# A change to a kernel

A Trainium2 kernel in Tile for eight cores. Each change is traced through the code before it is run; then its result is given, and at the end why.

## The inputs

From the reference program:

~~~python
D_MODEL = 2048
BATCH = 1
SEQ = 512
DEPTH = 1
MIX_WIDTH = D_MODEL
CONV_CH = MIX_WIDTH // 2
CONV_GROUPS = 8
CONV_K = 31
GDN_HEAD_DIM = 128
GDN_V_HEADS = (MIX_WIDTH // 2) // GDN_HEAD_DIM
GDN_QK_HEADS = GDN_V_HEADS // 2
GDN_K_WIDTH = GDN_QK_HEADS * GDN_HEAD_DIM
GDN_V_WIDTH = GDN_V_HEADS * GDN_HEAD_DIM
SHORT_CONV_K = 4
CHUNK = 64
D_FF = ((8 * D_MODEL // 3 + 255) // 256) * 256
FFN_CONV_K = 3
EPS = 1e-6
IN_WIDTH = 2 * CONV_CH + 2 * GDN_K_WIDTH + 2 * GDN_V_WIDTH + 2 * GDN_V_HEADS
kernel_name = "hymba_style_conformer_conv_gated_deltanet_convffn"
_drawn_inputs = setup_float32
def setup_float32(seed: int = 0) -> dict:
    key = jax.random.key(0)
    ks = jax.random.split(key, 24)
    L = DEPTH
    def nrm(k, shape, scale):
        return jax.random.normal(k, shape, jnp.float32) * scale
    dt = jnp.exp(jax.random.uniform(ks[10], (L, GDN_V_HEADS), jnp.float32,
                                    np.log(1e-3).astype(np.float32), np.log(1e-1).astype(np.float32)))
    return {
        "x": nrm(ks[0], (BATCH, SEQ, D_MODEL), 1.0),
        "mix_norm_g": 1.0 + nrm(ks[1], (L, D_MODEL), 0.02),
        "w_in": nrm(ks[2], (L, D_MODEL, IN_WIDTH), D_MODEL ** -0.5),
        "conv_dw_w": nrm(ks[3], (L, CONV_K, CONV_CH), CONV_K ** -0.5),
        "conv_dw_b": nrm(ks[4], (L, CONV_CH), 0.02),
        "conv_ln_g": 1.0 + nrm(ks[5], (L, CONV_CH), 0.02),
        "conv_ln_b": nrm(ks[6], (L, CONV_CH), 0.02),
        "conv_pw_w": nrm(ks[7], (L, CONV_CH, CONV_CH), CONV_CH ** -0.5),
        "conv_pw_b": nrm(ks[8], (L, CONV_CH), 0.02),
        "gdn_conv_w": nrm(ks[9], (L, SHORT_CONV_K, 2 * GDN_K_WIDTH + GDN_V_WIDTH), SHORT_CONV_K ** -0.5),
        "gdn_a_log": jnp.log(jax.random.uniform(ks[11], (L, GDN_V_HEADS), jnp.float32, 1.0, 16.0)),
        "gdn_dt_bias": dt + jnp.log(-jnp.expm1(-dt)),
        "gdn_norm_g": 1.0 + nrm(ks[12], (L, GDN_HEAD_DIM), 0.02),
        "w_out": nrm(ks[13], (L, MIX_WIDTH, D_MODEL), MIX_WIDTH ** -0.5),
        "ffn_norm_g": 1.0 + nrm(ks[14], (L, D_MODEL), 0.02),
        "w_up": nrm(ks[15], (L, D_MODEL, 2 * D_FF), D_MODEL ** -0.5),
        "ffn_conv_w": nrm(ks[16], (L, FFN_CONV_K, D_FF), FFN_CONV_K ** -0.5),
        "ffn_conv_b": nrm(ks[17], (L, D_FF), 0.02),
        "w_down": nrm(ks[18], (L, D_FF, D_MODEL), D_FF ** -0.5),
        "final_norm_g": 1.0 + nrm(ks[19], (D_MODEL,), 0.02),
    }
def setup_float32(seed=0):
    import zlib
    import numpy as np
    out = dict(_drawn_inputs(seed))
    spreads = {}
    factors = {'mix_norm_g': 3.407,
     'conv_dw_b': 19.443,
     'conv_ln_g': 44.416,
     'conv_ln_b': 52.816,
     'conv_pw_b': 35.264,
     'gdn_norm_g': 7.378,
     'ffn_norm_g': 11.71,
     'ffn_conv_b': 16.857,
     'final_norm_g': 8.491}
    for name, (base, spread) in spreads.items():
        noise = np.random.default_rng([zlib.crc32(name.encode()), seed]).standard_normal(out[name].shape)
        drawn = base * np.exp(spread * noise) if base else spread * noise
        out[name] = __import__('jax').numpy.asarray(drawn.astype(out[name].dtype))
    for name, factor in factors.items():
        out[name] = (out[name] * factor).astype(out[name].dtype)
    return out
def setup_inputs():
    return {k: jnp.asarray(v).astype(jnp.bfloat16) for k, v in setup_float32(0).items()}
~~~

## The kernel

This version passes the check below. Parts that the changes do not touch are left out, as marked.

~~~python
from concourse import mybir
import concourse.bass as bass
BF = mybir.dt.bfloat16
F32 = mybir.dt.float32
I32 = mybir.dt.int32
ALU = mybir.AluOpType
ACTF = mybir.ActivationFunctionType
GRP = [list(range(8))]
EPS = 1e-6
AX8 = ("core_a", "core_b", "hbm")
def input_shard_spec():
    return {
        "ffn_norm_g": (None, AX8),
        "conv_dw_w": (None, None, AX8),
        "conv_dw_b": (None, AX8),
        "conv_ln_g": (None, AX8),
        "conv_ln_b": (None, AX8),
        "conv_pw_w": (None, None, AX8),
        "conv_pw_b": (None, AX8),
        "w_out": (None, None, AX8),
        "ffn_conv_w": (None, None, AX8),
        "ffn_conv_b": (None, AX8),
        "w_down": (None, AX8, None),
    }
def kernel(tc, ins, outs):
    nc = tc.nc
    out = outs[0]
    PE, DVE, ACT, POOL, SP = nc.tensor, nc.vector, nc.scalar, nc.gpsimd, nc.sync
    with tc.sbuf_pool(name="keep", bufs=1) as kp, tc.psum_pool(name="ps", bufs=1) as pp:
        mix_cm = tc.sbuf_pool(name="mix", bufs=1)
        mp = mix_cm.__enter__()
        def T(shape, dt=BF, name=None, pool=None, tag=None, bufs=None):
            kw = {}
            if tag is not None:
                kw["tag"] = tag
            if bufs is not None:
                kw["bufs"] = bufs
            return (pool or mp).tile(shape, dt, name=name, **kw)
        def PS(shape, dt=F32, name=None, tag="ps", bufs=4):
            return pp.tile(shape, dt, name=name, tag=tag, bufs=bufs)
        def sync_dep(inst, on, why):
            tc.add_manual_dep(inst.ins, on.ins.name, mybir.DependencyInfo(mybir.DependencyClass.Sync, mybir.DependencyReason.DATA),
                              reason=why)
# ... lines 44 to 59 left out
        def xs(t, c):
            return x2[c // 2][:, t, c % 2, :]
        def ld_w(dst, off, rows=slice(0, 2048)):
            return SP.dma_start(out=dst, in_=win[rows, off].rearrange("(k p) c -> p k c", p=128))
        def rsqrt(dst, src, scale):
            n = dst.shape[0]
            ACT.activation(dst, src, ACTF.Ln, scale=scale, bias=epst[0:n])
            ACT.activation(dst, dst, ACTF.Exp, scale=-0.5)
        xg = T([128, 16, 512], name="xg")
        ss = T([128, 4, 4], F32, name="ss")
        with tc.manual_schedule():
# ... lines 71 to 129 left out
            tmpm = T([128, 4, 128], name="tmpm", tag="A1")
            def lm(ls):
                for l in ls:
                    DVE.tensor_scalar(tmpm[:, l % 4, :], yl[:], float(1 << l), -1.0, ALU.is_ge, ALU.mult)
                for l in ls:
                    DVE.scalar_tensor_tensor(lmask[:, l, :], yl[:], float(2 << l), tmpm[:, l % 4, :], ALU.is_lt, ALU.mult)
# ... lines 136 to 148 left out
            def row_rstd():
                DVE.tensor_reduce(sst[:], ss[:], mybir.AxisListType.X, ALU.add)
                rsqrt(rst[:], sst[:], 1.0 / 2048)
                for c in range(4):
                    DVE.tensor_scalar(dgt[:, c, :], identf[:], rst[:, c:c + 1], None, ALU.mult)
            def row_bcast():
                for c in range(4):
                    PE.matmul(psr[:, c * 128:(c + 1) * 128], onesf[:], dgt[:, c, :], start=True, stop=True)
# ... lines 157 to 159 left out
            for c in range(4):
# ... lines 161 to 184 left out
                if c == 1:
# ... lines 186 to 189 left out
                    for i in range(4):
                        DVE.tensor_scalar(dgs[:, i, :], identb[:], prmA[:, i:i + 1], None, ALU.mult)
                if c == 2:
                    pstc = PS([128, 31], BF, name="pstc")
                    PE.transpose(pstc[:], prmc[:], identb[0:31, 0:31])
                    prmC = T([128, 31], F32, name="prmC")
                    ACT.copy(prmC[:], pstc[:])
            row_bcast()
            for i in range(4, 8):
                DVE.tensor_scalar(dgs[:, i, :], identb[:], prmA[:, i:i + 1], None, ALU.mult)
            dgw = T([128, 31, 128], name="dgw", tag="x0")
            for i in range(31):
                POOL.tensor_scalar(dgw[:, i, :], cmat[:], prmC[:, i:i + 1], None, ALU.mult)
        wvz = T([128, 16, 2, 128], name="wvz", tag="w2")
        ld_w(wvz[:, :, 0, :], bass.ds(pid * 128 + 3072, 128))
        ld_w(wvz[:, :, 1, :], bass.ds(pid * 128 + 4096, 128))
        wpw = T([128, 8, 128], name="wpw")
        SP.dma_start(out=wpw[:], in_=ins["conv_pw_w"][0].rearrange("(k p) c -> p k c", p=128))
        xr = T([128, 4, 256], name="xr")
        SP.dma_start(out=xr[:], in_=ins["x"][0, :, bass.ds(pid * 256, 256)].rearrange("(t p) c -> p t c", p=128))
        wo = T([128, 16, 256], name="wo", tag="w1")
        chain = [SP.dma_start(out=wo[:, 8 * i:8 * i + 8], in_=ins["w_out"][0, 1024 * i:1024 * i + 1024, :].rearrange(
            "(k p) c -> p k c", p=128)) for i in range(2)]
        POOL.memset(prm3[:], 0.0)
        SP.dma_start(out=prm3[0:2, :], in_=ins["ffn_norm_g"][0].rearrange("(r c) -> r c", c=128))
        for w in range(3):
            SP.dma_start(out=prm3[2 + 5 * w:7 + 5 * w, :],
                         in_=ins["ffn_conv_w"][0, w, 0:640].rearrange("(r c) -> r c", c=128))
        SP.dma_start(out=prm3[17:22, :], in_=ins["ffn_conv_b"][0, 0:640].rearrange("(r c) -> r c", c=128))
        SP.dma_start(out=prm3[22:25, 0:64], in_=ins["ffn_conv_w"][0, :, 640:704])
        SP.dma_start(out=prm3[25:26, 0:64], in_=ins["ffn_conv_b"][:, 640:704])
        g8 = T([8, 256], name="g8")
        SP.dma_start(out=g8[:], in_=ins["final_norm_g"][:].rearrange("(q f) -> q f", q=8))
        wup = T([128, 16, 2, 704], name="wup", pool=kp)
        wupt = T([128, 16, 2, 64], name="wupt", pool=kp)
        for k in range(0, 16, 2):
            rows = slice(k * 128, (k + 2) * 128)
            for s in range(2):
                d = SP.dma_start(out=wup[:, k:k + 2, s, :],
                                 in_=ins["w_up"][0, rows, bass.ds(pid * 704 + 5632 * s, 704)].rearrange(
                                     "(k p) c -> p k c", p=128))
                sync_dep(d, chain[-2], "few loads in flight, so that exchanges do not queue behind them")
                chain.append(d)
        ENG = {mybir.EngineType.PE, mybir.EngineType.Activation, mybir.EngineType.DVE}
        man = tc.manual_schedule(engines=ENG)
        man.__enter__()
        def clampy(src, nm, n=512):
            y = T([128, n], name=f"y{nm}", tag="YC", bufs=2)
            DVE.tensor_scalar(y[:], src, -43.0, None, ALU.max)
            return y
        def sig1(y, nm, n=512):
            e = T([128, n], F32, name=f"e{nm}", tag="f32", bufs=5)
            ACT.activation(e[:], y[:], ACTF.Exp, scale=-1.0)
            return e
        def sig2(e):
            ACT.activation(e[:], e[:], ACTF.Ln, bias=1.0)
        def sig3(e, nm, n=512):
            g = T([128, n], name=f"g{nm}", tag="SG", bufs=2)
            ACT.activation(g[:], e[:], ACTF.Exp, scale=-1.0)
            return g
        def sigm(y, nm, n=512):
            e = sig1(y, nm, n)
            sig2(e)
            return sig3(e, nm, n)
        def scaled(psrc, nm):
            buf = T([128, 515], name=f"cb{nm}")
            DVE.memset(buf[:, 0:3], 0.0)
            DVE.tensor_tensor(buf[:, 3:515], psrc[:], rsb[:], ALU.mult)
            return buf
        def short_conv(buf, d0, nm, t0=0, n=512):
            pc = PS([128, n], name=f"pc{nm}")
            for j in range(4):
                PE.matmul(pc[:], dgs[:, d0 + j, :], buf[:, t0 + j:t0 + j + n], start=(j == 0), stop=(j == 3))
            return pc
        class Proj:
            def __init__(self, w, s, nm):
                self.w, self.s, self.nm, self.p = w, s, nm, None
            def go(self, k0, k1):
                if self.p is None:
                    self.p = PS([128, 512], name=f"pj{self.nm}", tag="acc", bufs=3)
                for k in range(k0, k1):
                    PE.matmul(self.p[:], self.w[:, k, self.s, :], xg[:, k, :], start=(k == 0), stop=(k == 15))
        pg, pa = Proj(wag, 1, "g"), Proj(wag, 0, "a")
        pv, pz = Proj(wvz, 0, "v"), Proj(wvz, 1, "z")
# ... lines 274 to 308 left out
        lnb = T([128, 4], F32, name="lnb")
# ... lines 310 to 314 left out
        pgr = PS([128, 4, 128], name="pgr", tag="acc", bufs=3)
# ... lines 316 to 318 left out
        gc = T([128, 4], F32, name="gc")
# ... lines 320 to 323 left out
        dif = T([128, 4, 128], F32, name="dif", tag="f32", bufs=5)
        for h in range(2):
# ... lines 326 to 333 left out
            pnk.append(t_)
            pg.go(10 + 3 * h, 13 + 3 * h)
            if h == 0:
                DVE.tensor_tensor(dif[:], pgr[:], gc[:].unsqueeze(2).to_broadcast([128, 4, 128]), ALU.subtract)
        lnb4 = lnb[:].unsqueeze(2).to_broadcast([128, 4, 128])
        dmx = T([128, 4, 128], F32, name="dmx", tag="f32", bufs=5)
        DVE.scalar_tensor_tensor(dmx[:], dif[:], 0.0, lnb4, ALU.max, ALU.subtract)
        for h in range(2):
            t_ = T([128, 256], F32, name=f"rk{h}", tag="f32", bufs=5)
            ACT.activation(t_[:], pnk[h][:], ACTF.Ln, bias=epst[:])
            rk.append(t_)
        for h in range(2):
            ACT.activation(rk[h][:], rk[h][:], ACTF.Exp, scale=-0.5)
        for h in range(2):
            DVE.scalar_tensor_tensor(kn[:, 2 * h:2 * h + 2, :].rearrange("p c f -> p (c f)"), sk[h][:], 1.0, rk[h][:], ALU.mult, ALU.mult)
        dB = T([128, 4, 128], name="dB")
        ACT.activation(dB[:], dmx[:], ACTF.Exp, scale=-1.0)
        pa.go(0, 2)
        pkk = PS([128, 4, 128], name="pkk")
        lb = T([128, 4, 128], name="lb")
        nl = T([128, 7, 4, 128], name="nl", tag="x1")
        idb2 = identb[:].unsqueeze(1).to_broadcast([128, 2, 128])
        ptt = PS([128, 4, 128], BF, name="ptt")
        tn = [T([128, 2, 128], name=f"tn0{h}", tag=f"tn{h}", bufs=2) for h in range(2)]
        tt = [T([128, 2, 128], name=f"tt0{h}", tag=f"tt{h}", bufs=2) for h in range(2)]
        def level_mask(l, h):
            cs = slice(2 * h, 2 * h + 2)
            DVE.tensor_tensor(nl[:, l, cs], lb[:, cs], lmask[:, l, :].unsqueeze(1).to_broadcast([128, 2, 128]), ALU.mult)
        for h in range(2):
            cs = slice(2 * h, 2 * h + 2)
            for c in (2 * h, 2 * h + 1):
                PE.matmul(pkk[:, c, :], kn[:, c, :], kn[:, c, :], start=True, stop=True)
            pa.go(2 + 2 * h, 4 + 2 * h)
            DVE.tensor_tensor(lb[:, cs], pkk[:, cs], dB[:, cs], ALU.mult)
            level_mask(0, h)
            DVE.tensor_tensor(tn[h][:], nl[:, 0, cs], idb2, ALU.add)
        for h in range(2):
            cs = slice(2 * h, 2 * h + 2)
            for c in range(2):
                PE.transpose(ptt[:, 2 * h + c, :], tn[h][:, c, :], identb[:])
            pa.go(6 + 2 * h, 8 + 2 * h)
            ACT.copy(tt[h][:], ptt[:, cs])
            level_mask(1, h)
        lm((4, 5, 6))
        for i in range(8, 12):
            DVE.tensor_scalar(dgs[:, i, :], identb[:], prmA[:, i:i + 1], None, ALU.mult)
        ag = T([128, 512], name="ag", tag="A2")
        DVE.tensor_tensor(ag[:], pg.p[:], rsb[:], ALU.mult)
        eag = sig1(clampy(ag[:], "a"), "a")
        fac = T([128, 4, 4], F32, name="fac")
        DVE.tensor_copy(fac[:, 0, :], lnb[:])
        DVE.tensor_tensor(fac[:, 1, :], lnb[:], gc[:], ALU.add)
        DVE.tensor_copy(fac[:, 3, :], pgr[:, :, 127])
        DVE.tensor_tensor(fac[:, 2, :], fac[:, 3, :], gc[:], ALU.subtract)
        fill = []
        def later(fn, cost=0.0):
            fill.append((cost, fn))
        def F(us):
            while fill and us > 0:
                cost, fn = fill.pop(0)
                fn()
                us -= cost
            while fill and fill[0][0] == 0.0:
                fill.pop(0)[1]()
        def mm(pj, k0, k1):
            for k in range(k0, k1):
                later(lambda k=k: pj.go(k, k + 1), 0.263)
        V = {}
        def conv_in():
            sig2(eag)
            th = sig3(eag, "a")
            av = T([128, 512], name="av", tag="A1")
            DVE.tensor_tensor(av[:], pa.p[:], rsb[:], ALU.mult)
            ub = T([128, 542], name="ub")
            DVE.memset(ub[:, 0:30], 0.0)
            DVE.tensor_tensor(ub[:, 30:542], th[:], av[:], ALU.mult)
            V["ub"] = ub
        def gate_factors():
            ef = T([128, 4, 4], F32, name="ef")
            ACT.activation(ef[:], fac[:], ACTF.Exp)
            eg = T([128, 4, 128], name="eg")
            ACT.activation(eg[:], pgr[:], ACTF.Exp)
            dmn = T([128, 4, 128], F32, name="dmn", tag="f32", bufs=5)
            DVE.tensor_scalar(dmn[:], dif[:], 0.0, None, ALU.min)
            dT = T([128, 4, 128], name="dT")
            ACT.activation(dT[:], dmn[:], ACTF.Exp)
            DVE.tensor_tensor(dT[:], dT[:], minc[:].unsqueeze(1).to_broadcast([128, 4, 128]), ALU.mult)
            V.update(ef=ef, eg=eg, dT=dT)
        prm = T([128, 5], F32, name="prm")
        cb = T([128, 1], F32, name="cb")
        def col(i):
            return prm[:, i:i + 1]
        def conv_par():
            pstb = PS([128, 5], BF, name="pstb")
            PE.transpose(pstb[:], prmb[:], identb[0:5, 0:5])
            DVE.tensor_copy(prm[:], pstb[:])
            dwb = T([128, 1], name="dwb")
            DVE.tensor_copy(dwb[:], pstb[:, 0:1])
            V["dwb"] = dwb
        def conv_par2():
            dwb = V["dwb"]
            pcb = PS([128, 1], name="pcb")
            PE.matmul(pcb[:], cmat[:], dwb[:], start=True, stop=True)
            DVE.tensor_copy(cb[:], pcb[:])
        pus = {}
        def conv_mm(h, j):
            if j == 0:
                pus[h] = PS([128, 256], name=f"pu{h}", tag="acc", bufs=3)
            PE.matmul(pus[h][:], dgw[:, j, :], V["ub"][:, j + 256 * h:j + 256 * h + 256], start=(j == 0), stop=(j == 30))
        def gather(dst, src, stream, pat="R p f -> S p R f"):
            with tc.collective(replica_groups=GRP, shared_outs=[dst], sems=1, stream=stream) as cc:
                inc = cc.remote_dma_broadcast_einops(dst, src, remote_sem=cc.sems[0], repeat=pat)
                cc.wait_inc(cc.sems[0], inc, acquire=[dst])
        uall = T([128, 8, 512], name="uall", tag="w0")
        aall = T([128, 8, 512], name="aall", tag="x0")
        oall = T([128, 8, 512], name="oall", tag="x1")
        def tail(h):
            W = {}
            def s1():
                W["sq"] = T([128, 256], name=f"sqc{h}", tag="SQ", bufs=2)
                ACT.activation(W["sq"][:], pus[h][:], ACTF.Square, bias=cb[:])
            def s2():
                pvr = PS([128, 256], name=f"pvr{h}")
                PE.matmul(pvr[:], onesm[:], W["sq"][:], start=True, stop=True)
                W["rl"] = T([128, 256], F32, name=f"rl{h}", tag="f32", bufs=5)
                rsqrt(W["rl"][:], pvr[:], 1.0)
            def s3():
                un = T([128, 256], F32, name=f"un{h}", tag="f32", bufs=5)
                DVE.scalar_tensor_tensor(un[:], pus[h][:], cb[:], W["rl"][:], ALU.add, ALU.mult)
                DVE.tensor_scalar(un[:], un[:], col(1), col(2), ALU.mult, ALU.add)
                W["un"] = un
                W["y"] = clampy(un[:], f"u{h}", 256)
            def s4():
                W["g"] = sigm(W["y"], f"u{h}", 256)
            def s5():
                um = T([128, 256], name=f"umine{h}")
                DVE.tensor_tensor(um[:], W["un"][:], W["g"][:], ALU.mult)
                gather(uall[:, :, h * 256:(h + 1) * 256], um[:], f"u{h}")
            return s1, s2, s3, s4, s5
        def pointwise(h):
            tk = slice(h * 256, (h + 1) * 256)
            pp_ = PS([128, 256], name=f"pp{h}", tag="acc", bufs=3)
            for k in range(8):
                PE.matmul(pp_[:], wpw[:, k, :], uall[:, k, tk], start=(k == 0), stop=(k == 7))
            am = T([128, 256], name=f"amine{h}")
            ACT.activation(am[:], pp_[:], ACTF.Identity, bias=col(3))
            gather(aall[:, :, tk], am[:], f"a{h}")
        def kt():
            pkt = PS([128, 4, 128], BF, name="pkt")
            for c in range(4):
                PE.transpose(pkt[:, c, :], kn[:, c, :], identb[:])
            kT = T([128, 4, 128], name="kT", tag="YC", bufs=2)
            ACT.copy(kT[:], pkt[:])
            V["kbg"] = T([128, 4, 128], name="kbg")
            V["kd"] = T([128, 4, 128], name="kd")
            for c in range(4):
                DVE.tensor_scalar(V["kbg"][:, c, :], kT[:, c, :], V["ef"][:, 1, c:c + 1], None, ALU.mult)
            for c in range(4):
                DVE.tensor_scalar(V["kd"][:, c, :], kT[:, c, :], V["ef"][:, 2, c:c + 1], None, ALU.mult)
        def v1():
            V["vb0"] = scaled(pv.p, "v")
        def v2():
            V["pcv"] = short_conv(V["vb0"], 8, "v")
            V["yv"] = clampy(V["pcv"][:], "v")
        def v3():
            g = sigm(V["yv"], "v")
            V["vs"] = T([128, 512], name="sv")
            DVE.tensor_tensor(V["vs"][:], V["pcv"][:], g[:], ALU.mult)
        def v4():
            pvt = PS([128, 4, 128], BF, name="pvt")
            for c in range(4):
                PE.transpose(pvt[:, c, :], V["vs"][:, c * 128:(c + 1) * 128], identb[:])
            V["vb"] = T([128, 4, 128], name="vb")
            for c in range(4):
                DVE.tensor_scalar(V["vb"][:, c, :], pvt[:, c, :], V["ef"][:, 0, c:c + 1], None, ALU.mult)
        def q2():
            V["pcq"] = short_conv(qb, 4, "q")
            V["yq"] = clampy(V["pcq"][:], "q")
        def q3():
            g = sigm(V["yq"], "q")
            V["qs"] = T([128, 512], name="sq")
            DVE.tensor_tensor(V["qs"][:], V["pcq"][:], g[:], ALU.mult)
            V["sqq"] = T([128, 512], name="sqq", tag="SQ", bufs=2)
            DVE.tensor_tensor(V["sqq"][:], V["qs"][:], V["qs"][:], ALU.mult)
        def q4():
            pn = PS([128, 512], name="pnq")
            PE.matmul(pn[:], onesb[:, 0:128], V["sqq"][:], start=True, stop=True)
            r = T([128, 512], F32, name="rq", tag="f32", bufs=5)
            rsqrt(r[:], pn[:], 1.0)
            V["qn"] = T([128, 4, 128], name="qn")
            DVE.scalar_tensor_tensor(V["qn"][:].rearrange("p c f -> p (c f)"), V["qs"][:], 128.0 ** -0.5, r[:], ALU.mult, ALU.mult)
        def q5():
            pqk = PS([128, 4, 128], name="pqk")
            for c in range(4):
                PE.matmul(pqk[:, c, :], kn[:, c, :], V["qn"][:, c, :], start=True, stop=True)
            V["qk"] = T([128, 4, 128], name="qk")
            DVE.tensor_tensor(V["qk"][:], pqk[:], V["dT"][:], ALU.mult)
            V["qg"] = T([128, 4, 128], name="qg")
            DVE.tensor_tensor(V["qg"][:], V["qn"][:], V["eg"][:], ALU.mult)
        zs = T([128, 512], name="zs")
        def z1():
            V["zz"] = T([128, 512], name="zz", tag="A2")
            DVE.tensor_tensor(V["zz"][:], pz.p[:], rsb[:], ALU.mult)
            V["yz"] = clampy(V["zz"][:], "z")
        def z2():
            DVE.tensor_tensor(zs[:], V["zz"][:], sigm(V["yz"], "z")[:], ALU.mult)
        t0, t1 = tail(0), tail(1)
        def cm(h, j0, j1):
            for j in range(j0, j1):
                later(lambda j=j: conv_mm(h, j), 0.131)
        prf = T([128, 26], F32, name="prf", pool=kp)
        gfin = T([128, 256], name="gfin", pool=kp)
        bsum = T([128, 128], F32, name="bsum", pool=kp)
        def ffn_par():
            pst3 = PS([128, 26], BF, name="pst3")
            PE.transpose(pst3[:], prm3[:], identb[0:26, 0:26])
            DVE.tensor_copy(prf[:], pst3[:])
            selq = T([128, 128], name="selq")
            xm = T([128, 128], I32, name="xm")
            DVE.tensor_scalar(xm[:], ii[:], 7, None, ALU.bitwise_and)
            DVE.tensor_tensor(selq[:], xm[:], jj[:], ALU.is_equal)
            pgf = PS([128, 256], name="pgf")
            PE.matmul(pgf[:], selq[0:8, :], g8[:], start=True, stop=True)
            ACT.copy(gfin[:], pgf[:])
            DVE.tensor_scalar(bsum[:], xo[:], 8.0, None, ALU.is_lt)
        x1g, ssr, xres, p1s, xbs = [], [], [], [], []
        def wo_a(h, m, k0, k1):
            if m == 0 and k0 == 0:
                p1s.append(PS([128, 2, 256], name=f"p1{h}", tag="acc", bufs=3))
            p1, tk = p1s[h], slice(h * 256, (h + 1) * 256)
            if k0 == 0:
                for t in range(2):
                    PE.matmul(p1[:, m, t * 128:(t + 1) * 128], xr[:, 2 * h + t, m * 128:(m + 1) * 128], identb[:],
                              start=(m == 0 and t == 0), stop=False, skip_group_check=True)
            for k in range(k0, k1):
                PE.matmul(p1[:, m, :], wo[:, k, m * 128:(m + 1) * 128], aall[:, k, tk], start=False, stop=False,
                          skip_group_check=True)
        def wo_o(h):
            p1, tk = p1s[h], slice(h * 256, (h + 1) * 256)
            for m in range(2):
                for k in range(8):
                    PE.matmul(p1[:, m, :], wo[:, 8 + k, m * 128:(m + 1) * 128], oall[:, k, tk], start=False,
                              stop=(k == 7), skip_group_check=True)
            xb = T([128, 2, 256], name=f"xb{h}", pool=kp)
            xgm = T([128, 2, 256], name=f"xgm{h}", pool=kp)
            sqx = T([128, 2, 256], name=f"sqx{h}", tag="SQ", bufs=2)
            for m in range(2):
                DVE.tensor_copy(xb[:, m, :], p1[:, m, :])
            for m in range(2):
                DVE.tensor_scalar(xgm[:, m, :], xb[:, m, :], prf[:, m:m + 1], None, ALU.mult)
            ACT.activation(sqx[:], xb[:], ACTF.Square)
            xbs.append(xb)
            pss = PS([1, 256], name=f"pss{h}")
            ssm = T([1, 256], F32, name=f"ssm{h}", pool=kp)
            xgh = T([128, 8, 512], name=f"xgh{h}", pool=kp)
            ssh = T([8, 256], F32, name=f"ssh{h}", pool=kp)
            x1g.append(xgh)
            ssr.append(ssh)
            def rest():
                for m in range(2):
                    PE.matmul(pss[:], onesb[:, 0:1], sqx[:, m, :], start=(m == 0), stop=(m == 1))
                DVE.tensor_copy(ssm[:], pss[:])
                with tc.collective(replica_groups=GRP, shared_outs=[xgh[:], ssh[:]], sems=1, stream=f"x{h}") as cc:
                    inc = cc.remote_dma_broadcast_einops(xgh[:], xgm[:].rearrange("p m t -> p (m t)"), remote_sem=cc.sems[0],
                                                         repeat="R p f -> S p R f")
                    inc += cc.remote_dma_broadcast_einops(ssh[:], ssm[:], remote_sem=cc.sems[0], repeat="R p t -> S (R p) t")
                    cc.wait_inc(cc.sems[0], inc, acquire=[xgh[:], ssh[:]])
            return rest
        later(q2, 1.05)
        mm(pa, 10, 16)
        later(conv_in)
        mm(pv, 0, 2)
        later(q3)
        mm(pv, 2, 4)
        later(conv_par, 0.1)
        later(gate_factors)
        mm(pv, 4, 8)
        later(conv_par2, 0.05)
        cm(0, 0, 15)
        later(q4, 0.27)
        cm(0, 15, 31)
        later(t0[0])
        cm(1, 0, 6)
        later(t0[1], 0.13)
        cm(1, 6, 14)
        later(t0[2])
        later(kt, 0.27)
        cm(1, 14, 20)
        later(t0[3])
        cm(1, 20, 31)
        later(t0[4])
        later(t1[0])
        mm(pv, 8, 10)
        later(t1[1], 0.13)
        mm(pv, 10, 14)
        later(t1[2])
        mm(pv, 14, 16)
        later(t1[3])
        later(v1)
        later(q5, 0.27)
        mm(pz, 0, 4)
        later(t1[4])
        later(v2, 1.05)
        mm(pz, 4, 10)
        later(v3)
        mm(pz, 10, 16)
        later(z1)
        later(lambda: pointwise(0), 1.05)
        later(v4, 0.27)
        later(ffn_par, 0.3)
        for l in range(1, 7):
            m2, tn2, tt2 = [], [], []
            for h in range(2):
                pm = PS([128, 2, 128], name=f"pm{l}{h}")
                for c in range(2):
                    PE.matmul(pm[:, c, :], nl[:, l, 2 * h + c, :], tt[h][:, c, :], start=True, stop=True)
                m = T([128, 2, 128], name=f"m2{l}{h}", tag=f"m2{h}", bufs=2)
                (DVE.tensor_copy if h == 0 else ACT.copy)(m[:], pm[:])
                m2.append(m)
            if l < 6:
# ... lines 654 to 656 left out
            for h in range(2):
                p = PS([128, 2, 128], name=f"pt{l}{h}")
                for c in range(2):
                    PE.matmul(p[:, c, :], tn[h][:, c, :], m2[h][:, c, :], start=True, stop=False)
                    PE.matmul(p[:, c, :], identb[:], tt[h][:, c, :], start=False, stop=True)
                t_ = T([128, 2, 128], name=f"tt{l}{h}", tag=f"tt{h}", bufs=2)
                ACT.copy(t_[:], p[:])
                tt2.append(t_)
                if l < 6:
# ... lines 666 to 668 left out
                    t_ = T([128, 2, 128], name=f"tn{l}{h}", tag=f"tn{h}", bufs=2)
                    DVE.tensor_tensor(t_[:], p[:], tn[h][:], ALU.add)
                    tn2.append(t_)
            F(0.6)
            tt = tt2
            tn = tn2
        def tts(c):
            return tt[c // 2][:, c % 2, :]
        F(1000.0)
        ef, kbg, kd, vb, qk, qg = (V[n] for n in ("ef", "kbg", "kd", "vb", "qk", "qg"))
        pu2 = PS([128, 4, 128], name="pu2")
        for c in range(4):
            PE.matmul(pu2[:, c, :], tts(c), vb[:, c, :], start=True, stop=True)
        uu = T([128, 4, 128], name="uu")
        ACT.copy(uu[:], pu2[:])
        pw_ = PS([128, 4, 128], name="pw_")
        for c in range(4):
            PE.matmul(pw_[:, c, :], tts(c), kbg[:, c, :], start=True, stop=True)
        wt = T([128, 4, 128], name="wt")
        DVE.tensor_copy(wt[:], pw_[:])
        pwT = PS([128, 4, 128], name="pwT")
        for c in range(4):
            PE.matmul(pwT[:, c, :], kbg[:, c, :], tts(c), start=True, stop=True)
        pointwise(1)
        nwT = T([128, 4, 128], name="nwT")
        ACT.activation(nwT[:], pwT[:], ACTF.Copy, scale=-1.0)
        pA = PS([128, 3, 128], name="pA")
        for c in range(1, 3):
            PE.matmul(pA[:, c, :], wt[:, c, :], kd[:, c, :], start=True, stop=True)
        aT = T([128, 3, 128], name="aT")
        for c in range(1, 3):
            DVE.scalar_tensor_tensor(aT[:, c, :], identf[:], ef[:, 3, c:c + 1], pA[:, c, :], ALU.mult, ALU.subtract)
        st = T([128, 4, 128], name="st")
        pvn = [PS([128, 2, 128], name=f"pvn{h}") for h in range(2)]
        po = [PS([128, 2, 128], name=f"po{h}") for h in range(2)]
        vn = [T([128, 2, 128], name=f"vn{h}") for h in range(2)]
        def vnew(c):
            PE.matmul(pvn[c // 2][:, c % 2, :], tts(c), vb[:, c, :], start=True, stop=(c == 0))
            if c > 0:
                PE.matmul(pvn[c // 2][:, c % 2, :], nwT[:, c, :], st[:, c, :], start=False, stop=True)
        def outp(c):
            PE.matmul(po[c // 2][:, c % 2, :], vn[c // 2][:, c % 2, :], qk[:, c, :], start=True, stop=(c == 0))
            if c > 0:
                PE.matmul(po[c // 2][:, c % 2, :], st[:, c, :], qg[:, c, :], start=False, stop=True)
        O = [{}, {}]
        def norm1(h):
            osq = T([128, 256], name=f"osq{h}", tag="SQ", bufs=2)
            ACT.activation(osq[:], po[h][:].rearrange("p c f -> p (c f)"), ACTF.Square)
            pos = PS([128, 256], name=f"pos{h}")
            PE.matmul(pos[:], onesm[:], osq[:], start=True, stop=True)
            ro = T([128, 256], F32, name=f"ro{h}", tag="f32", bufs=5)
            rsqrt(ro[:], pos[:], 1.0)
            O[h]["ro"] = ro
        def norm2(h):
            tk = slice(h * 256, (h + 1) * 256)
            rz = T([128, 256], F32, name=f"rz{h}", tag="f32", bufs=5)
            DVE.scalar_tensor_tensor(rz[:], O[h]["ro"][:], col(4), zs[:, tk], ALU.mult, ALU.mult)
            om = T([128, 256], name=f"omine{h}")
            DVE.tensor_tensor(om[:], po[h][:].rearrange("p c f -> p (c f)"), rz[:], ALU.mult)
            gather(oall[:, :, tk], om[:], f"o{h}")
        for c in range(3):
            pS = PS([128, 128], name=f"pS{c}")
            PE.matmul(pS[:], kd[:, c, :], uu[:, c, :], start=True, stop=(c == 0))
            if c > 0:
                PE.matmul(pS[:], aT[:, c, :], st[:, c, :], start=False, stop=True)
            DVE.tensor_copy(st[:, c + 1, :], pS[:])
            if c == 0:
                vnew(0)
                wo_a(0, 0, 0, 4)
            if c == 1:
                vnew(1)
                ACT.copy(vn[0][:], pvn[0][:])
                wo_a(0, 0, 4, 8)
        outp(0)
        outp(1)
        vnew(2)
        vnew(3)
        ACT.copy(vn[1][:], pvn[1][:])
        wo_a(0, 1, 0, 6)
        norm1(0)
        outp(2)
        outp(3)
        z2()
        norm2(0)
        norm1(1)
        wo_a(0, 1, 6, 8)
        norm2(1)
        wo_a(1, 0, 0, 8)
        rest0 = wo_o(0)
        wo_a(1, 1, 0, 8)
        rest0()
        wo_o(1)()
        man.__exit__(None, None, None)
        mix_cm.__exit__(None, None, None)
        late_cm = tc.sbuf_pool(name="late", bufs=1, reuse_waits="tile")
# ... lines 764 to 769 left out
        def rstd2(h):
            pr2 = PS([128, 256], name=f"pr2{h}")
            PE.matmul(pr2[:], onesf[0:8, :], ssr[h][:], start=True, stop=True)
            r2 = T([128, 256], F32, name=f"r2{h}", pool=lp)
            rsqrt(r2[:], pr2[:], 1.0 / 2048)
            rs2.append(r2)
        def up(h, m):
            M = 128 if m < 5 else 64
            gu = gus[m]
            o = h * 256
            def xk(k):
                return x1g[h][:, k // 2, (k % 2) * 256:(k % 2 + 1) * 256]
            if m < 5:
                pgu = PS([128, 2, 256], name=f"pgu{h}{m}", tag="acc", bufs=3)
                for s in range(2):
                    for k in range(16):
                        PE.matmul(pgu[:, s, :], wup[:, k, s, m * 128:m * 128 + 128], xk(k),
                                  start=(k == 0), stop=(k == 15), skip_group_check=True)
                if m == 0:
                    rstd2(h)
                DVE.tensor_tensor(gu[:, :, 2 + o:258 + o], pgu[:], rs2[h][:].unsqueeze(1).to_broadcast([128, 2, 256]), ALU.mult)
            else:
                pgu = PS([128, 256], name=f"pgu{h}{m}", tag="acc", bufs=3)
                for k in range(16):
                    PE.matmul(pgu[:], wupt[:, k].rearrange("p s f -> p (s f)"), xk(k), start=(k == 0), stop=(k == 15))
                for s in range(2):
                    ps_ = slice(64 * s, 64 * s + 64)
                    DVE.tensor_tensor(gu[0:64, s, 2 + o:258 + o], pgu[ps_, :], rs2[h][ps_, :], ALU.mult)
            if m < 5:
                ws = [prf[0:M, 2 + 5 * w + m:3 + 5 * w + m] for w in range(3)]
                bb = prf[0:M, 17 + m:18 + m]
            else:
                ws = [prf[0:M, 22 + w:23 + w] for w in range(3)]
                bb = prf[0:M, 25:26]
            c1 = T([128, 256], name=f"c1{h}{m}", pool=lp, tag="c1", bufs=2)
            c2 = T([128, 256], name=f"c2{h}{m}", pool=lp, tag="c2", bufs=2)
            DVE.tensor_scalar(c1[0:M], gu[0:M, 0, o:o + 256], ws[0], bb, ALU.mult, ALU.add)
            DVE.scalar_tensor_tensor(c2[0:M], gu[0:M, 0, o + 1:o + 257], ws[1], c1[0:M], ALU.mult, ALU.add)
            c3 = T([128, 256], name=f"c3{h}{m}", pool=lp, tag="c3", bufs=2)
            DVE.scalar_tensor_tensor(c3[0:M], gu[0:M, 0, o + 2:o + 258], ws[2], c2[0:M], ALU.mult, ALU.add)
            e = T([128, 256], F32, name=f"fe{h}{m}", pool=lp, tag="fe", bufs=2)
            c5 = T([128, 256], name=f"c5{h}{m}", pool=lp, tag="c5", bufs=2)
            DVE.tensor_scalar(c5[0:M], c3[0:M], -43.0, None, ALU.max)
            ACT.activation(e[0:M], c5[0:M], ACTF.Exp, scale=-1.0)
            ACT.activation(e[0:M], e[0:M], ACTF.Ln, bias=1.0)
            sl = T([128, 256], name=f"sl{h}{m}", pool=lp, tag="sl", bufs=2)
            ACT.activation(sl[0:M], e[0:M], ACTF.Exp, scale=-1.0)
            c4 = T([128, 256], name=f"c4{h}{m}", pool=lp, tag="c4", bufs=2)
            DVE.tensor_tensor(c4[0:M], c3[0:M], gu[0:M, 1, 2 + o:258 + o], ALU.mult)
            DVE.tensor_tensor(act[0:M, m, o:o + 256], sl[0:M], c4[0:M], ALU.mult)
        def down(t):
            part = T([128, 2048], name=f"part{t}", pool=lp, tag="part", bufs=2)
            for cc4 in range(4):
                cs = slice(cc4 * 512, (cc4 + 1) * 512)
                pd = PS([128, 512], name=f"pd{t}{cc4}", tag="acc", bufs=3)
                for k in range(6):
                    M = 128 if k < 5 else 64
# ... lines 827 to 837 left out
        def final(t, red):
            y = T([128, 256], F32, name=f"y{t}", pool=lp, tag="y", bufs=2)
            DVE.tensor_tensor(y[:], red[:], xres[t // 2][:, t % 2, :], ALU.add)
            jk = T([128, 256], name=f"jk{t}", pool=lp, tag="jk", bufs=2)
            sy = T([128, 1], F32, name=f"sy{t}", pool=lp, tag="sy", bufs=2)
            ACT.activation(jk[:], y[:], ACTF.Square, accum_out=sy[:])
            pf = PS([128, 1], name=f"pf{t}")
            PE.matmul(pf[:], bsum[:], sy[:], start=True, stop=True)
# ... lines 846 to 850 left out
            with tc.collective(replica_groups=GRP, shared_outs=[ev[:]], sems=1, stream=f"f{t}") as cc:
                inc = cc.remote_dma_broadcast_einops(ev[:], fo[:], remote_sem=cc.sems[0], repeat="R p f -> S p R f")
                cc.wait_inc(cc.sems[0], inc, acquire=[ev[:]])
            (SP if t % 2 == 0 else ACT).dma_start(
                out=out[0, t * 128:(t + 1) * 128, :].rearrange("(r j) (q f) -> (j q) r f", j=16, q=8), in_=ev[:])
        wdn = T([128, 6, 2048], name="wdn", pool=lp)
        up(0, 0)
        DVE.tensor_copy(wupt[:], wup[:, :, :, 640:704])
        for h in range(2):
            xb = xbs[h]
            pxt = PS([128, 2, 256], BF, name=f"pxt{h}")
            for t in range(2):
                for m in range(2):
                    PE.transpose(pxt[:, t, m * 128:(m + 1) * 128], xb[:, m, t * 128:(t + 1) * 128], identb[:])
            xrow = T([128, 2, 256], name=f"xrow{h}", pool=kp)
            gate = ACT.copy(xrow[:], pxt[:])
            xrs = T([128, 2, 256], name=f"xrs{h}", pool=kp)
            with tc.collective(replica_groups=GRP, shared_outs=[xrs[:]], sems=1, stream=f"r{h}") as cc:
# ... lines 869 to 871 left out
            xres.append(xrs)
        for ks_, src in (((slice(0, 128), slice(0, 3)), ins["w_down"][0, 0:384, :].rearrange("(k p) c -> p k c", p=128)),
                         ((slice(0, 128), slice(3, 5)), ins["w_down"][0, 384:640, :].rearrange("(k p) c -> p k c", p=128)),
                         ((slice(0, 64), 5), ins["w_down"][0, 640:704, :])):
            wd = SP.dma_start(out=wdn[ks_[0], ks_[1], :], in_=src)
            sync_dep(wd, gate, "keep the queues free for the exchanges")
        for m in range(1, 6):
            up(0, m)
# ... lines 880 to 891 left out
~~~

## The check

Each version is built for the chip and then run in the instruction-level simulator with its race detector on. The run must end, and the outputs must be finite and agree with the reference within bounds. A version can fail by a data race, a semaphore race, a deadlock, NaN or inf, wrong values, a read of memory that it has not written, or a refusal by the build. The simulator fills memory that was never written with NaN and refuses most reads of bytes that still belong to an earlier tile. Tile gives a tile its slot at its first write; tiles of one tag take their slots in the order in which the code first writes them, while other ready work may be reordered; a deadlock over slots is found when the kernel is built.

## Change 1, to the kernel above

~~~diff
--- before.py
+++ after.py
@@ -207,9 +207,6 @@
         SP.dma_start(out=wpw[:], in_=ins["conv_pw_w"][0].rearrange("(k p) c -> p k c", p=128))
         xr = T([128, 4, 256], name="xr")
         SP.dma_start(out=xr[:], in_=ins["x"][0, :, bass.ds(pid * 256, 256)].rearrange("(t p) c -> p t c", p=128))
-        wo = T([128, 16, 256], name="wo", tag="w1")
-        chain = [SP.dma_start(out=wo[:, 8 * i:8 * i + 8], in_=ins["w_out"][0, 1024 * i:1024 * i + 1024, :].rearrange(
-            "(k p) c -> p k c", p=128)) for i in range(2)]
         POOL.memset(prm3[:], 0.0)
         SP.dma_start(out=prm3[0:2, :], in_=ins["ffn_norm_g"][0].rearrange("(r c) -> r c", c=128))
         for w in range(3):
@@ -220,6 +217,7 @@
         SP.dma_start(out=prm3[25:26, 0:64], in_=ins["ffn_conv_b"][:, 640:704])
         g8 = T([8, 256], name="g8")
         SP.dma_start(out=g8[:], in_=ins["final_norm_g"][:].rearrange("(q f) -> q f", q=8))
+        chain = []
         wup = T([128, 16, 2, 704], name="wup", pool=kp)
         wupt = T([128, 16, 2, 64], name="wupt", pool=kp)
         for k in range(0, 16, 2):
@@ -228,8 +226,14 @@
                 d = SP.dma_start(out=wup[:, k:k + 2, s, :],
                                  in_=ins["w_up"][0, rows, bass.ds(pid * 704 + 5632 * s, 704)].rearrange(
                                      "(k p) c -> p k c", p=128))
-                sync_dep(d, chain[-2], "few loads in flight, so that exchanges do not queue behind them")
+                if len(chain) > 1:
+                    sync_dep(d, chain[-2], "few loads in flight, so that exchanges do not queue behind them")
                 chain.append(d)
+        wo = T([128, 16, 256], name="wo", tag="x0")
+        def load_wo():
+            for i in range(2):
+                SP.dma_start(out=wo[:, 8 * i:8 * i + 8], in_=ins["w_out"][0, 1024 * i:1024 * i + 1024, :].rearrange(
+                    "(k p) c -> p k c", p=128))
         ENG = {mybir.EngineType.PE, mybir.EngineType.Activation, mybir.EngineType.DVE}
         man = tc.manual_schedule(engines=ENG)
         man.__enter__()
@@ -350,7 +354,7 @@
         ACT.activation(dB[:], dmx[:], ACTF.Exp, scale=-1.0)
         pa.go(0, 2)
         pkk = PS([128, 4, 128], name="pkk")
-        lb = T([128, 4, 128], name="lb")
+        lb = T([128, 4, 128], name="lb", tag="lb")
         nl = T([128, 7, 4, 128], name="nl", tag="x1")
         idb2 = identb[:].unsqueeze(1).to_broadcast([128, 2, 128])
         ptt = PS([128, 4, 128], BF, name="ptt")
@@ -374,17 +378,6 @@
             pa.go(6 + 2 * h, 8 + 2 * h)
             ACT.copy(tt[h][:], ptt[:, cs])
             level_mask(1, h)
-        lm((4, 5, 6))
-        for i in range(8, 12):
-            DVE.tensor_scalar(dgs[:, i, :], identb[:], prmA[:, i:i + 1], None, ALU.mult)
-        ag = T([128, 512], name="ag", tag="A2")
-        DVE.tensor_tensor(ag[:], pg.p[:], rsb[:], ALU.mult)
-        eag = sig1(clampy(ag[:], "a"), "a")
-        fac = T([128, 4, 4], F32, name="fac")
-        DVE.tensor_copy(fac[:, 0, :], lnb[:])
-        DVE.tensor_tensor(fac[:, 1, :], lnb[:], gc[:], ALU.add)
-        DVE.tensor_copy(fac[:, 3, :], pgr[:, :, 127])
-        DVE.tensor_tensor(fac[:, 2, :], fac[:, 3, :], gc[:], ALU.subtract)
         fill = []
         def later(fn, cost=0.0):
             fill.append((cost, fn))
@@ -399,26 +392,45 @@
             for k in range(k0, k1):
                 later(lambda k=k: pj.go(k, k + 1), 0.263)
         V = {}
-        def conv_in():
-            sig2(eag)
-            th = sig3(eag, "a")
+        def sig_steps(key, y, n=512):
+            def a():
+                V["e" + key] = sig1(y(), key, n)
+            def b():
+                sig2(V["e" + key])
+            def c():
+                V["g" + key] = sig3(V["e" + key], key, n)
+            return a, b, c
+        def ag_in():
+            V["ag"] = T([128, 512], name="ag", tag="A2")
+            DVE.tensor_tensor(V["ag"][:], pg.p[:], rsb[:], ALU.mult)
+            V["yag"] = clampy(V["ag"][:], "a")
+        def ub_in():
             av = T([128, 512], name="av", tag="A1")
             DVE.tensor_tensor(av[:], pa.p[:], rsb[:], ALU.mult)
             ub = T([128, 542], name="ub")
             DVE.memset(ub[:, 0:30], 0.0)
-            DVE.tensor_tensor(ub[:, 30:542], th[:], av[:], ALU.mult)
+            DVE.tensor_tensor(ub[:, 30:542], V["ga"][:], av[:], ALU.mult)
             V["ub"] = ub
-        def gate_factors():
-            ef = T([128, 4, 4], F32, name="ef")
-            ACT.activation(ef[:], fac[:], ACTF.Exp)
-            eg = T([128, 4, 128], name="eg")
-            ACT.activation(eg[:], pgr[:], ACTF.Exp)
-            dmn = T([128, 4, 128], F32, name="dmn", tag="f32", bufs=5)
-            DVE.tensor_scalar(dmn[:], dif[:], 0.0, None, ALU.min)
-            dT = T([128, 4, 128], name="dT")
-            ACT.activation(dT[:], dmn[:], ACTF.Exp)
-            DVE.tensor_tensor(dT[:], dT[:], minc[:].unsqueeze(1).to_broadcast([128, 4, 128]), ALU.mult)
-            V.update(ef=ef, eg=eg, dT=dT)
+        def facs():
+            fac = T([128, 4, 4], F32, name="fac")
+            DVE.tensor_copy(fac[:, 0, :], lnb[:])
+            DVE.tensor_copy(fac[:, 3, :], pgr[:, :, 127])
+            DVE.tensor_tensor(fac[:, 1, :], lnb[:], gc[:], ALU.add)
+            DVE.tensor_tensor(fac[:, 2, :], fac[:, 3, :], gc[:], ALU.subtract)
+            V["ef"] = T([128, 4, 4], F32, name="ef")
+            ACT.activation(V["ef"][:], fac[:], ACTF.Exp)
+            V["dmn"] = T([128, 4, 128], F32, name="dmn", tag="dmn")
+            DVE.tensor_scalar(V["dmn"][:], dif[:], 0.0, None, ALU.min)
+        def eg_():
+            V["eg"] = T([128, 4, 128], name="eg")
+            ACT.activation(V["eg"][:], pgr[:], ACTF.Exp)
+        def dT_():
+            V["dT"] = T([128, 4, 128], name="dT")
+            ACT.activation(V["dT"][:], V["dmn"][:], ACTF.Exp)
+            DVE.tensor_tensor(V["dT"][:], V["dT"][:], minc[:].unsqueeze(1).to_broadcast([128, 4, 128]), ALU.mult)
+        def dgs_v():
+            for i in range(8, 12):
+                DVE.tensor_scalar(dgs[:, i, :], identb[:], prmA[:, i:i + 1], None, ALU.mult)
         prm = T([128, 5], F32, name="prm")
         cb = T([128, 1], F32, name="cb")
         def col(i):
@@ -445,7 +457,7 @@
                 inc = cc.remote_dma_broadcast_einops(dst, src, remote_sem=cc.sems[0], repeat=pat)
                 cc.wait_inc(cc.sems[0], inc, acquire=[dst])
         uall = T([128, 8, 512], name="uall", tag="w0")
-        aall = T([128, 8, 512], name="aall", tag="x0")
+        aall = T([128, 8, 512], name="aall", tag="w1")
         oall = T([128, 8, 512], name="oall", tag="x1")
         def tail(h):
             W = {}
@@ -495,10 +507,6 @@
         def v2():
             V["pcv"] = short_conv(V["vb0"], 8, "v")
             V["yv"] = clampy(V["pcv"][:], "v")
-        def v3():
-            g = sigm(V["yv"], "v")
-            V["vs"] = T([128, 512], name="sv")
-            DVE.tensor_tensor(V["vs"][:], V["pcv"][:], g[:], ALU.mult)
         def v4():
             pvt = PS([128, 4, 128], BF, name="pvt")
             for c in range(4):
@@ -509,10 +517,12 @@
         def q2():
             V["pcq"] = short_conv(qb, 4, "q")
             V["yq"] = clampy(V["pcq"][:], "q")
+        def v3():
+            V["vs"] = T([128, 512], name="sv")
+            DVE.tensor_tensor(V["vs"][:], V["pcv"][:], V["gv"][:], ALU.mult)
         def q3():
-            g = sigm(V["yq"], "q")
             V["qs"] = T([128, 512], name="sq")
-            DVE.tensor_tensor(V["qs"][:], V["pcq"][:], g[:], ALU.mult)
+            DVE.tensor_tensor(V["qs"][:], V["pcq"][:], V["gq"][:], ALU.mult)
             V["sqq"] = T([128, 512], name="sqq", tag="SQ", bufs=2)
             DVE.tensor_tensor(V["sqq"][:], V["qs"][:], V["qs"][:], ALU.mult)
         def q4():
@@ -549,7 +559,7 @@
             PE.transpose(pst3[:], prm3[:], identb[0:26, 0:26])
             DVE.tensor_copy(prf[:], pst3[:])
             selq = T([128, 128], name="selq")
-            xm = T([128, 128], I32, name="xm")
+            xm = T([128, 128], I32, name="xm", tag="lb")
             DVE.tensor_scalar(xm[:], ii[:], 7, None, ALU.bitwise_and)
             DVE.tensor_tensor(selq[:], xm[:], jj[:], ALU.is_equal)
             pgf = PS([128, 256], name="pgf")
@@ -580,7 +590,7 @@
             for m in range(2):
                 DVE.tensor_copy(xb[:, m, :], p1[:, m, :])
             for m in range(2):
-                DVE.tensor_scalar(xgm[:, m, :], xb[:, m, :], prf[:, m:m + 1], None, ALU.mult)
+                V["gate"] = DVE.tensor_scalar(xgm[:, m, :], xb[:, m, :], prf[:, m:m + 1], None, ALU.mult)
             ACT.activation(sqx[:], xb[:], ACTF.Square)
             xbs.append(xb)
             pss = PS([1, 256], name=f"pss{h}")
@@ -599,48 +609,27 @@
                     inc += cc.remote_dma_broadcast_einops(ssh[:], ssm[:], remote_sem=cc.sems[0], repeat="R p t -> S (R p) t")
                     cc.wait_inc(cc.sems[0], inc, acquire=[xgh[:], ssh[:]])
             return rest
-        later(q2, 1.05)
-        mm(pa, 10, 16)
-        later(conv_in)
-        mm(pv, 0, 2)
-        later(q3)
-        mm(pv, 2, 4)
-        later(conv_par, 0.1)
-        later(gate_factors)
-        mm(pv, 4, 8)
-        later(conv_par2, 0.05)
-        cm(0, 0, 15)
-        later(q4, 0.27)
-        cm(0, 15, 31)
-        later(t0[0])
-        cm(1, 0, 6)
-        later(t0[1], 0.13)
-        cm(1, 6, 14)
-        later(t0[2])
-        later(kt, 0.27)
-        cm(1, 14, 20)
-        later(t0[3])
-        cm(1, 20, 31)
-        later(t0[4])
-        later(t1[0])
-        mm(pv, 8, 10)
-        later(t1[1], 0.13)
-        mm(pv, 10, 14)
-        later(t1[2])
-        mm(pv, 14, 16)
-        later(t1[3])
-        later(v1)
-        later(q5, 0.27)
-        mm(pz, 0, 4)
-        later(t1[4])
-        later(v2, 1.05)
-        mm(pz, 4, 10)
-        later(v3)
-        mm(pz, 10, 16)
-        later(z1)
-        later(lambda: pointwise(0), 1.05)
-        later(v4, 0.27)
-        later(ffn_par, 0.3)
+        def put(*items):
+            for it in items:
+                if callable(it):
+                    later(it)
+                elif callable(it[0]):
+                    later(*it)
+                elif it[0] is conv_in:
+                    cm(*it[1:])
+                else:
+                    mm(*it)
+        conv_in = object()
+        a3, q3s, v3s = (sig_steps("a", lambda: V["yag"]), sig_steps("q", lambda: V["yq"]), sig_steps("v", lambda: V["yv"]))
+        put((q2, 1.05), ag_in, (pa, 10, 12), a3[0], (pa, 12, 14), facs, lambda: lm((4, 5, 6)), (pa, 14, 16), a3[1], (pv, 0, 2), a3[2], ub_in,
+            (pv, 2, 5), q3s[0], eg_, (pv, 5, 7), q3s[1], (pv, 7, 9), q3s[2], dgs_v, (pv, 9, 11), q3,
+            (pv, 11, 13), (q4, 0.27), (pv, 13, 16), v1, dT_, (conv_par, 0.1), (conv_in, 0, 0, 4), (v2, 1.05),
+            (conv_par2, 0.05), (conv_in, 0, 4, 8), v3s[0], (conv_in, 0, 8, 12), v3s[1], (conv_in, 0, 12, 16), v3s[2],
+            (conv_in, 0, 16, 20), v3, (kt, 0.27), (conv_in, 0, 20, 26), (v4, 0.27), (conv_in, 0, 26, 31), t0[0],
+            (conv_in, 1, 0, 4), (q5, 0.27), (conv_in, 1, 4, 6), (t0[1], 0.13), (conv_in, 1, 6, 14), t0[2],
+            (conv_in, 1, 14, 20), t0[3], (conv_in, 1, 20, 28), t0[4], (conv_in, 1, 28, 31), load_wo, t1[0], (pz, 0, 3),
+            (t1[1], 0.13), (pz, 3, 7), t1[2], (pz, 7, 10), t1[3], (pz, 10, 14), t1[4], (pz, 14, 16), z1,
+            (lambda: pointwise(0), 1.05), z2, (ffn_par, 0.3))
         for l in range(1, 7):
             m2, tn2, tt2 = [], [], []
             for h in range(2):
@@ -674,7 +663,9 @@
             tn = tn2
         def tts(c):
             return tt[c // 2][:, c % 2, :]
-        F(1000.0)
+        need = v4
+        while any(it[1] is need for it in fill) or any(it[1] is q5 for it in fill):
+            F(0.1)
         ef, kbg, kd, vb, qk, qg = (V[n] for n in ("ef", "kbg", "kd", "vb", "qk", "qg"))
         pu2 = PS([128, 4, 128], name="pu2")
         for c in range(4):
@@ -689,9 +680,10 @@
         pwT = PS([128, 4, 128], name="pwT")
         for c in range(4):
             PE.matmul(pwT[:, c, :], kbg[:, c, :], tts(c), start=True, stop=True)
-        pointwise(1)
+        F(0.8)
         nwT = T([128, 4, 128], name="nwT")
         ACT.activation(nwT[:], pwT[:], ACTF.Copy, scale=-1.0)
+        F(0.5)
         pA = PS([128, 3, 128], name="pA")
         for c in range(1, 3):
             PE.matmul(pA[:, c, :], wt[:, c, :], kd[:, c, :], start=True, stop=True)
@@ -734,25 +726,31 @@
             DVE.tensor_copy(st[:, c + 1, :], pS[:])
             if c == 0:
                 vnew(0)
-                wo_a(0, 0, 0, 4)
+                F(0.5)
             if c == 1:
                 vnew(1)
                 ACT.copy(vn[0][:], pvn[0][:])
-                wo_a(0, 0, 4, 8)
+                F(0.5)
+        F(0.3)
         outp(0)
         outp(1)
         vnew(2)
         vnew(3)
         ACT.copy(vn[1][:], pvn[1][:])
-        wo_a(0, 1, 0, 6)
+        F(0.6)
         norm1(0)
         outp(2)
         outp(3)
-        z2()
+        while any(it[1] is z2 for it in fill):
+            F(0.1)
         norm2(0)
         norm1(1)
-        wo_a(0, 1, 6, 8)
+        F(0.8)
         norm2(1)
+        F(1000.0)
+        pointwise(1)
+        for m in range(2):
+            wo_a(0, m, 0, 8)
         wo_a(1, 0, 0, 8)
         rest0 = wo_o(0)
         wo_a(1, 1, 0, 8)
@@ -855,7 +853,9 @@
                 out=out[0, t * 128:(t + 1) * 128, :].rearrange("(r j) (q f) -> (j q) r f", j=16, q=8), in_=ev[:])
         wdn = T([128, 6, 2048], name="wdn", pool=lp)
         up(0, 0)
-        DVE.tensor_copy(wupt[:], wup[:, :, :, 640:704])
+        wt_i = DVE.tensor_copy(wupt[:], wup[:, :, :, 640:704])
+        tc.add_manual_dep(wt_i.ins, V["gate"].ins.name, mybir.DependencyInfo(mybir.DependencyClass.NoSync, mybir.DependencyReason.DATA),
+                          reason="its load comes late")
         for h in range(2):
             xb = xbs[h]
             pxt = PS([128, 2, 256], BF, name=f"pxt{h}")
~~~

### Trace

1. Diff, hunk by hunk.
- The `wo` tile (tag w1) and its two loads go; `chain` starts empty and its dependency is guarded by `len(chain) > 1`.
- `wo` takes tag x0 and is filled by `load_wo()`, called later.
- `lb` gets tag "lb", which `xm` will share.
- `lm((4,5,6))`, dgs 8..11, `ag`, `eag` and `fac` leave the straight code.
- New fill functions: `sig_steps`, `ag_in`, `ub_in`, `facs`, `eg_`, `dT_`, `dgs_v`. `dmn` gets its own tag (2 KiB).
- `aall` moves from x0 to w1. `v3`, `q3` take their sigmoid from V.
- `V["gate"]` records the last xgm write. A new `put` list holds the fill order.
- `F(1000.0)` becomes bounded draining; `pointwise(1)`, `wo_a(0,…)` and `z2` move.
- The `wupt` copy gets a NoSync edge to `V["gate"]`.

2. Load chain. Trip k=0, s=0: length 0, no edge. s=1: length 1, no edge. k=2, s=0: length 2, edge to load 0. Last trip, load 15: edge to load 13. Every edge points back, and each load writes its own part of `wup`. No cycle.

3. Tag x0: does `wo` overwrite `dgw` while it is read? `dgw` is 31*128*2 = 7936 B, `wo` 16*256*2 = 8192 B, the size `aall` had there. Readers of `dgw` are `conv_mm`. The list runs conv 0 over 0-4, 4-8, 8-12, 12-16, 16-20, 20-26, 26-31 and conv 1 over 0-4, 4-6, 6-14, 14-20, 20-28, 28-31. `load_wo` follows the last; the slot release waits for all those matmuls. SP is outside `ENG`; its load waits on PE work that needs only `ub` and `dgw`, nothing from a later SP load. The first reader, `wo_a`, stands after `F(1000.0)`, so both loads precede it in the record.

4. Tag w1: the earlier holder's allocation is in a left-out line; `wag` is the likely one, last read by `pa` at k=15. `aall` is first written by the gather of `pointwise(0)`, near the list's end. Size 8*512*2 = 8192 B, the size `wo` had in w1. The order of gathers is now u0, u1, a0, o0, o1, a1 on all cores; o0 needs no a1 data, and each has its own stream and semaphore.

5. `put` dispatch. A bare function goes to `later`. `(q2, 1.05)` has a callable head. `(conv_in, 0, 0, 4)` has the `object()` head and becomes `cm(0,0,4)`. `(pa,10,12)` is a Proj with no `__call__`, so `mm`. `conv_in` is bound before `put` runs. The drain loops test `it[1]`, the function, with `v4`, `q5`, `z2` stored as themselves, and `F(0.1)` pops at least one item, so they end.

6. Values before use in V. `ag_in` < a3[0] < a3[1] < a3[2] < `ub_in` < first conv. pa covers 10..16, pv 0..16 before `v1`, pz 0..16 before `z1`. `facs` (ef, dmn) < `dT_`, `kt`, `v4`. `q2` < q3s < `q3` < `q4` < `q5`, with `eg_` and `dT_` before `q5`. `dgs_v` < `v2`. `conv_par` < `conv_par2` < t0[0], which reads `cb`. `z2` runs before `norm2(0)`, and `ffn_par` before `wo_o` reads `prf`. All hold.

7. Does `lm((4,5,6))` still come before `level_mask(4, h)`? The loop's mask lines seem to be among the left-out 654 to 656 (`if l < 6`), presumably preparing l+1 as masks 0 and 1 are made before the loop. With only the end-of-trip F, trip 1's `F(0.6)` pops `q2` (1.05) and the free `ag_in`. The next pops pa 10, 11, a3[0] and pa 12 (0.6-0.789 < 0). The next F of any positive amount pops pa 13, then `facs` and `lm` at cost zero. With only the end-of-trip F, `lm` would land at the end of trip 3, too late for a mask 4 made at that trip's start. One further F per trip puts it in trip 2. The deciding lines are left out; this stays a possible fault only.

8. `tmpm` has tag A1, as has `av`. `lm` uses l%4 = 0, 1, 2; `av` comes in `ub_in`, after `lm`. No reader of `tmpm` remains then.

9. Tag lb: would `xm` meet live readers of `lb`? `lb` is last read by the mask of level 6. `ffn_par` is the last fill item, with about 22 us of cost before it, and the visible loop budget is 0.6 a trip. The bounded drains come after the loop. `xm` is 512 B in a 1024 B slot.

10. Tag f32, 5 slots. `dif` lives until `facs`; after it come dmx, rk0, rk1, ea, with dmx and the rks finished before the loop. eq comes after `facs`. Later ones: rq, ev, then rl, un, e of each tail, ez, ro, rz, at most about three alive. `dmn` no longer uses it.

11. YC, 2 slots: yq, yag alive together; yag ends at a3[0], yq at q3s[0], before yv at `v2`. kT follows `v3`. SG: ga, gq, gv are each read before the next two. SQ: sqq is read in `q4` before sqc0.

12. acc, 3 slots: pg, pgr, pa alive; `ag_in` frees pg before `(pv,0,2)`. pgr ends at `eg_`, pa at `ub_in`, pv at `v1`, so pus0 has room. pus0 ends at t0[2]; pz opens beside pus1. pp0 and pp1 come before p1 of half 0 and 1.

13. ps, 4 slots: pcq is held from `q2` to `q3`, pcv from `v2` to `v3`, never together; the loop's tiles are each evacuated by a following copy or add. In the tail, po0, po1 and one pos or pvr make at most three. No slot cycle appears.

14. `wo_a(0, m, 0, 8)`: m=0, t=0 has `start=True`, which, as the Trainium skill's PSUM page states, clears the written bits of the whole bank. m=1 then writes without start and overwrites clear columns. p1 is 2*256*4 = 2048 B, one bank; the sum's terms are unchanged.

15. `wupt`: the edge to `V["gate"]` (h=1, m=1) joins two DVE instructions in program order; the data wait on the `wup` loads is Tile's own. The reader `up(h, 5)` is later.

16. Space: dmn adds 2048 B and xm's share saves 512 B, net 1.5 KiB; the total cannot be formed from the printed lines.

17. Weighing. No printed line yields a certain fault. The riskiest new access is the load of `wo` over `dgw`, closed by the slot release, which waits for the matmuls that read `dgw`. Left open are the position of `lm` against mask 4 (an unwritten read if it fails) and 1.5 KiB of space. The forecast is a pass.

Verdict before the run: it passes the check (chance of passing: 75 in 100).

### Result

The version passed the check.

## Why change 1 passed

A near version deadlocked:

~~~text
concourse.bass_interp.DeadlockException: Deadlock detected!
Tile oall_686 (needed by I-1208, InstRemoteDMABroadcastHostgenTriggerAnt from kernel.py::456) is waiting for a slot of tag 'x1' of pool 'mix' (bufs=1); all of that tag's slots are held by nl_650.
Tile wo_466 (needed by I-1196, InstDMACopy from kernel.py::235) is waiting for a slot of tag 'x0' of pool 'mix' (bufs=1); all of that tag's slots are held by dgw_398.
Tile av_797 (needed by I-798, InstTensorTensor from kernel.py::409) is waiting for a slot of tag 'A1' of pool 'mix' (bufs=1); all of that tag's slots are held by tmpm_192.
[cut]
~~~

From that version to this one:

~~~diff
--- before.py
+++ after.py
@@ -622,6 +622,6 @@
         conv_in = object()
         a3, q3s, v3s = (sig_steps("a", lambda: V["yag"]), sig_steps("q", lambda: V["yq"]), sig_steps("v", lambda: V["yv"]))
-        put((q2, 1.05), ag_in, (pa, 10, 12), a3[0], (pa, 12, 14), facs, (pa, 14, 16), a3[1], (pv, 0, 2), a3[2], ub_in,
-            (pv, 2, 5), q3s[0], eg_, (pv, 5, 7), lambda: lm((4, 5, 6)), q3s[1], (pv, 7, 9), q3s[2], dgs_v, (pv, 9, 11), q3,
+        put((q2, 1.05), ag_in, (pa, 10, 12), a3[0], (pa, 12, 14), facs, lambda: lm((4, 5, 6)), (pa, 14, 16), a3[1], (pv, 0, 2), a3[2], ub_in,
+            (pv, 2, 5), q3s[0], eg_, (pv, 5, 7), q3s[1], (pv, 7, 9), q3s[2], dgs_v, (pv, 9, 11), q3,
             (pv, 11, 13), (q4, 0.27), (pv, 13, 16), v1, dT_, (conv_par, 0.1), (conv_in, 0, 0, 4), (v2, 1.05),
             (conv_par2, 0.05), (conv_in, 0, 4, 8), v3s[0], (conv_in, 0, 8, 12), v3s[1], (conv_in, 0, 12, 16), v3s[2],
@@ -742,5 +742,6 @@
         outp(2)
         outp(3)
-        F(0.6)
+        while any(it[1] is z2 for it in fill):
+            F(0.1)
         norm2(0)
         norm1(1)
~~~

The weak place is tag `A1`, one slot in a pool with `bufs=1`, shared by `tmpm` and `av`. `tmpm` holds it until the last call of `lm` has run; `av` takes it at its first write, in `ub_in`. `man = tc.manual_schedule(engines=ENG)` includes DVE, and both writers are DVE instructions, so they keep written order there.

The passing list has `facs, lambda: lm((4, 5, 6))`, then `(pa, 14, 16), a3[1], (pv, 0, 2), a3[2], ub_in`. Every access of `tmpm` therefore precedes `av`, and the slot is free.

The near version called `lm` after `(pv, 5, 7)`, behind `ub_in`. The message names that pair: `av_797` (I-798, a TensorTensor) waits for `A1`, held by `tmpm_192`. The accesses that would free `tmpm` stood behind `av`. The other two lines are likely consequences: without `ub` the convolutions cannot finish with `dgw`, so `wo` waits for `x0`; the stalled level loop keeps `nl`, so `oall` waits for `x1`. The rule, that a tile takes its slot at first write and one tag's tiles follow code order, is stated in the check.

The second hunk between the two versions does not touch `A1`. It drains the list through `z2` before `norm2(0)`, so that `zs` is written before `norm2(0)` reads it. That is a separate requirement, which step 6 checked and which no printed line of the message names.

Before change 1, `lm((4, 5, 6))` stood in straight code ahead of `conv_in`, which protected it.

On a chip. No chip run of this version is shown, and a pass in the simulator leaves that open.

The trace in hindsight. The forecast was right. Step 8 decided it: `av` comes in `ub_in`, after `lm`, with no reader of `tmpm` left. Step 17 nevertheless ranked `wo` over `dgw` as the riskiest access; the near run shows that wait only beside the `A1` one.

Step 9's "about 22 us" recounts to 22.756 before `ffn_par`; its conclusion stands. Steps 4, 7, 9 and 16 leaned on left-out lines: the holder of `w1`, any further `F` in the loop, the mask lines and the space total. The pass settles step 7's doubt about mask 4 and step 16's about space for this build and the simulator.

To carry over. When straight code becomes deferred fill items, check for each single-slot tag that every use of the old tile stands, in the list's order, before the first write of the next tile of that tag on the same in-order engine.
